# A change to a kernel

A Trainium2 kernel in Tile. Each change is traced through the code before it is run; then its result is given, and at the end why.

## The inputs

From the reference program:

~~~python
D_MODEL = 1024
BATCH = 1
SEQ = 1024
DEPTH = 2
CTX_LEN = 256
GRID_W = 64
ROPE_BASE = 10000.0
NORM_EPS = 1e-6
NEG_INF = -1e30
A_HEADS = 8
A_KV_HEADS = 2
A_HEAD_DIM = 64
A_WIDTH = A_HEADS * A_HEAD_DIM
A_KV_WIDTH = A_KV_HEADS * A_HEAD_DIM
WINDOW = 128
A_BLOCK = 128
B_GROUPS = 8
B_WIDTH = D_MODEL // 2
B_GROUP_DIM = B_WIDTH // B_GROUPS
CHUNK = 128
EVEN_MIX = A_WIDTH + B_WIDTH
EVEN_SPLITS = [A_WIDTH, A_WIDTH + A_KV_WIDTH, A_WIDTH + 2 * A_KV_WIDTH,
               A_WIDTH + 2 * A_KV_WIDTH + B_WIDTH, A_WIDTH + 2 * A_KV_WIDTH + 2 * B_WIDTH]
EVEN_IN = A_WIDTH + 2 * A_KV_WIDTH + 2 * B_WIDTH + EVEN_MIX
C_HEADS = 16
C_NOPE = 64
C_ROPE = 32
C_V = 64
Q_RANK = 256
KV_RANK = 128
C_WIDTH = C_HEADS * C_V
ODD_SPLITS = [Q_RANK, Q_RANK + KV_RANK, Q_RANK + KV_RANK + C_ROPE]
ODD_IN = Q_RANK + KV_RANK + C_ROPE + C_WIDTH
Q_BLOCK = 128
N_EVEN = (DEPTH + 1) // 2
N_ODD = DEPTH // 2
kernel_name = 'hybrid_dit_window_gmlp_mla'
_drawn_inputs = setup_inputs
def setup_inputs(seed: int = 0) -> dict:
    key = jax.random.key(seed)
    ks = jax.random.split(key, 24)
    f32 = jnp.float32
    def nrm(k, shape, s=1.0):
        return jax.random.normal(k, shape, f32) * s
    def w(k, shape, fan_in, g=1.0):
        return nrm(k, shape, g * fan_in ** -0.5)
    def gain(k, shape):
        return 1.0 + nrm(k, shape, 0.05)
    return {
        'x': nrm(ks[0], (BATCH, SEQ, D_MODEL)),
        'c': nrm(ks[1], (BATCH, D_MODEL)),
        'ctx': nrm(ks[2], (BATCH, CTX_LEN, D_MODEL)),
        'c_ctx': nrm(ks[3], (D_MODEL,)),
        'norm_g': gain(ks[4], (DEPTH, D_MODEL)),
        'w_ada': w(ks[5], (DEPTH, D_MODEL, 3 * D_MODEL), D_MODEL, 0.5),
        'b_ada': nrm(ks[6], (DEPTH, 3 * D_MODEL), 0.02),
        'w_in0': w(ks[7], (N_EVEN, D_MODEL, EVEN_IN), D_MODEL),
        'sink0': nrm(ks[8], (N_EVEN, A_HEADS), 0.5),
        'gm_ln_g': gain(ks[9], (N_EVEN, B_WIDTH)),
        'gm_ln_b': nrm(ks[10], (N_EVEN, B_WIDTH), 0.02),
        'gm_ws': w(ks[11], (N_EVEN, B_GROUPS, CHUNK, CHUNK), CHUNK),
        'gm_bs': 1.0 + nrm(ks[12], (N_EVEN, B_GROUPS, CHUNK), 0.02),
        'w_out0': w(ks[13], (N_EVEN, EVEN_MIX, D_MODEL), EVEN_MIX),
        'w_in1': w(ks[14], (N_ODD, D_MODEL, ODD_IN), D_MODEL),
        'q_norm': gain(ks[15], (N_ODD, Q_RANK)),
        'w_qb': w(ks[16], (N_ODD, Q_RANK, C_HEADS * (C_NOPE + C_ROPE)), Q_RANK),
        'kv_norm': gain(ks[17], (N_ODD, KV_RANK)),
        'w_kvb': w(ks[18], (N_ODD, KV_RANK, C_HEADS * (C_NOPE + C_V)), KV_RANK),
        'w_out1': w(ks[19], (N_ODD, C_WIDTH, D_MODEL), C_WIDTH),
        'final_g': gain(ks[20], (D_MODEL,)),
    }
def setup_inputs(seed=0):
    import zlib
    import numpy as np
    out = dict(_drawn_inputs(seed))
    spreads = {}
    factors = {'ctx': 6.076,
     'norm_g': 4.853,
     'b_ada': 4.366,
     'sink0': 8.0,
     'gm_ln_g': 8.0,
     'gm_ln_b': 8.0,
     'gm_bs': 8.0,
     'q_norm': 8.0,
     'w_qb': 3.225,
     'kv_norm': 8.0}
    for name, (base, spread) in spreads.items():
        noise = np.random.default_rng([zlib.crc32(name.encode()), seed]).standard_normal(out[name].shape)
        drawn = base * np.exp(spread * noise) if base else spread * noise
        out[name] = __import__('jax').numpy.asarray(drawn.astype(out[name].dtype))
    for name, factor in factors.items():
        out[name] = (out[name] * factor).astype(out[name].dtype)
    return out
~~~

## The kernel

This version passes the check below. Parts that the changes do not touch are left out, as marked.

~~~python
from contextlib import ExitStack
import concourse.bass as bass
import concourse.tile as tile
from concourse import mybir
from concourse.masks import make_identity
F32 = mybir.dt.float32
F32R = mybir.dt.float32r
BF16 = mybir.dt.bfloat16
AF = mybir.ActivationFunctionType
ALU = mybir.AluOpType
AX = mybir.AxisListType
PSUM = bass.MemoryType.PSUM
DRAM = bass.MemoryType.DRAM
P = 128
D = 1024
KC = D // P
TL = 1024
TC = 256
T = TL + TC
NT = T // P
NTL = TL // P
GROUPS = [(0, 512), (512, 512), (1024, 256)]
EPS = 1e-6
NEG = -1e30
PTS = 5
class Kernel:
    def __init__(self, tc, ins, out):
        self.tc = tc
        self.nc = tc.nc
        self.i = ins
        self.out = out
        self.n = 0
        self.loads = []
    def nm(self, s):
        self.n += 1
        return f"{s}_{self.n}"
    def pool(self, es, name, bufs=1, **kw):
        return es.enter_context(self.tc.tile_pool(name=name, bufs=bufs, **kw))
    def t(self, pool, shape, dt, tag, bufs=None):
        kw = {} if bufs is None else {"bufs": bufs}
        return pool.tile(shape, dt, tag=tag, name=self.nm(tag), **kw)
    def wide(self):
        return self.t(self.ps, [P, 1024], F32, "s", bufs=2)
    def bank(self):
        return self.t(self.ps, [P, 512], F32, "b", bufs=self.banks)
    def open_psum(self):
        self.es_ps = ExitStack()
        self.ps = self.pool(self.es_ps, "ps", space=PSUM)
        self.banks = 4
    def hi(self, eng, hi, src):
        nc = self.nc
        if eng == "A":
            nc.scalar.copy(hi, src)
        elif eng == "V":
            nc.vector.tensor_copy(hi, src)
        else:
            nc.gpsimd.tensor_copy(hi, src)
    def lo(self, eng, lo, src, hi):
        e = self.nc.vector if eng == "V" else self.nc.gpsimd
        e.tensor_tensor(lo, src, hi.bitcast(F32), op=ALU.subtract)
    def mm3(self, out, ah, al, bh, bl, start, stop):
        mm = self.nc.tensor.matmul
        mm(out, lhsT=ah, rhs=bh, start=start, stop=False)
        mm(out, lhsT=ah, rhs=bl, start=False, stop=False)
        mm(out, lhsT=al, rhs=bh, start=False, stop=stop)
    def rstd(self, v, n):
        nc = self.nc
        r = self.t(self.small, [P, n], F32, "rs_r", bufs=4)
        w = self.t(self.small, [P, n], F32, "rs_w", bufs=4)
        nc.gpsimd.tensor_tensor(r, v, self.mhalf[:, 0:n], op=ALU.pow)
        nc.vector.tensor_tensor(w, r, r, op=ALU.mult)
        nc.vector.tensor_tensor(w, w, v, op=ALU.mult)
        nc.vector.tensor_scalar(w, w, -0.5, 1.5, op0=ALU.mult, op1=ALU.add)
        nc.vector.tensor_tensor(r, r, w, op=ALU.mult)
        return r
    def rms(self, ss, n, width):
        v = self.t(self.small, [P, n], F32, "rs_v", bufs=4)
        self.nc.vector.tensor_scalar(v, ss, 1.0 / width, EPS, op0=ALU.mult, op1=ALU.add)
        return self.rstd(v, n)
    def load(self, out, src):
        ins = self.nc.sync.dma_start(out, src)
        for prev in self.loads[-2:]:
            self.tc.add_manual_dep(ins.ins, prev.name,
                                   mybir.DependencyInfo(mybir.DependencyClass.NoSync, mybir.DependencyReason.DATA),
                                   reason="load order")
        self.loads.append(ins.ins)
        return ins
    def raw(self, src, shape, load=None):
        r = self.t(self.rawp, [P, D], F32, "raw", bufs=2)
        n = 1
        for s in shape[1:]:
            n *= s
        v = r[:, 0:n]
        if len(shape) == 3:
            v = v.rearrange("p (a b) -> p a b", a=shape[1])
        (load or self.nc.sync.dma_start)(v, src)
        return v
    def wblock(self, pool, src, kc=KC, eng=("A", "G"), load=None):
        raw = self.raw(src, [P, kc, P], load)
        step = min(4, kc)
        out = []
        for k in range(0, kc, step):
            h = self.t(pool, [P, step, P], F32R, "w_hi", bufs=4)
            l = self.t(pool, [P, step, P], F32R, "w_lo", bufs=4)
            self.hi(eng[0], h, raw[:, k:k + step])
            self.lo(eng[1], l, raw[:, k:k + step], h)
            out += [(h[:, j], l[:, j]) for j in range(step)]
        return out
    def project(self, w, xh, xl, g0, gn):
        ps = self.bank()[:, 0:gn]
        for _ in self.project_steps(ps, w, xh, xl, g0, gn, len(w)):
            pass
        return ps
    def project_steps(self, ps, w, xh, xl, g0, gn, step):
        for k, (wh, wl) in enumerate(w):
            self.mm3(ps, wh, wl, xh[:, k, g0:g0 + gn], xl[:, k, g0:g0 + gn], k == 0, k == len(w) - 1)
            if k % step == step - 1 and k < len(w) - 1:
                yield
    def silu2(self, out, ps):
        nc = self.nc
        nc.scalar.activation(out, ps, AF.Tanh, scale=0.5)
        nc.vector.scalar_tensor_tensor(out, out, 1.0, ps, op0=ALU.add, op1=ALU.mult)
    def run(self):
        nc = self.nc
        with ExitStack() as es:
# ... lines 126 to 130 left out
            self.ident = cp.tile([P, P], F32, name="ident")
            make_identity(nc, self.ident)
            self.ones = cp.tile([P, 64], F32, name="ones")
            nc.vector.memset(self.ones, 1.0)
            self.identb = cp.tile([P, P], BF16, name="identb")
            nc.vector.tensor_copy(self.identb, self.ident)
            self.mhalf = cp.tile([P, 16], F32, name="mhalf")
            nc.vector.memset(self.mhalf, -0.5)
            self.m_prev = cp.tile([P, P], BF16, name="m_prev")
            self.m_next = cp.tile([P, P], BF16, name="m_next")
# ... lines 141 to 144 left out
            self.q_d = dr.tile([512, T], F32, name="q_d")
            self.u_d = dr.tile([512, T], F32, name="u_d")
            self.y_d = dr.tile([D, T], F32, name="y_d")
            self.c_d = dr.tile([D, TL], F32, name="c_d")
            self.x1_d = dr.tile([TL, D], F32, name="x1_d")
            self.g1_d = dr.tile([D, TL], F32, name="g1_d")
            self.pe_d = dr.tile([512, TL], F32, name="pe_d")
            self.s_d = dr.tile([8, 2, TL], F32, name="s_d")
            self.r_d = dr.tile([8, 2, TL], F32, name="r_d")
            self.gate_d = dr.tile([4, 2, 512], F32, name="gate_d")
            self.aT = [cp.tile([P, 2, KC], F32, name=f"aT{l}") for l in range(2)]
            self.sT = [cp.tile([P, 2, KC], F32, name=f"sT{l}") for l in range(2)]
# ... lines 157 to 162 left out
    def ada_setup(self, load):
        nc, i, cp = self.nc, self.i, self.cp
        cc = cp.tile([P, KC, 2], F32, name="cc")
        load(cc, i["ccT"])
        self.ng = cp.tile([P, 2, KC], F32, name="ng")
        load(self.ng, i["ngT"])
        self.bt = self.wap.tile([P, 3, 512], F32, name="bt", bufs=1)
        nc.gpsimd.memset(self.bt, 0.0)
        self.cs = cp.tile([P, KC, 32], F32, name="cs")
        nc.vector.memset(self.cs, 0.0)
        th = cp.tile([P, KC, 2], F32, name="cth")
# ... lines 174 to 176 left out
    def ada_step(self, bank, k, ps, load=None):
        nc, i = self.nc, self.i
        for h in range(2):
            wa = self.t(self.wap, [P, D], F32, "wa")
            layer, c0 = (bank, h * D) if bank < 2 else (h, 2 * D)
            (load or nc.sync.dma_start)(wa, i["w_ada"][layer, k * P:(k + 1) * P, c0:c0 + D])
            for g in (2 * h, 2 * h + 1):
                nc.tensor.matmul(ps[32 * g:32 * g + 32, 0:512], lhsT=self.cs[:, k, :],
                                 rhs=wa[:, (g % 2) * 512:(g % 2 + 1) * 512], start=k == 0, stop=k == KC - 1)
    def ada_end(self, bank, ps):
# ... lines 187 to 198 left out
        for r in range(2):
# ... lines 200 to 203 left out
            nc.vector.tensor_copy(v(self.sT[bank][:, r]), w(0))
    def gate_tile(self, pool, layer, r):
        g = self.t(pool, [P, 2, 512], F32, "gate_bc", bufs=1)
        for h in range(2):
            self.nc.sync.dma_start(g[:, h], self.gate_d[2 * layer + h, r].partition_broadcast(P))
        return g
    def layer0_in(self):
# ... lines 211 to 213 left out
        hh = hp.tile([P, KC, T], F32R, name="h0h")
        hl = hp.tile([P, KC, T], F32R, name="h0l")
# ... lines 216 to 220 left out
        self.vt = kp.tile([P, NT, P], F32, name="vt")
        self.kk = [[kp.tile([P, T], F32R, name=f"k{a}{b}") for a in "hl"] for b in range(2)]
# ... lines 223 to 226 left out
        def load(g0, gn):
            xs = []
            for j in range(gn // P):
                x = self.t(xp, [P, D], F32, "x", bufs=5)
                load_(x, i["xs"][g0 + j * P:g0 + (j + 1) * P, :])
                xs.append(x)
            return xs
        def norm(xs):
            n = len(xs)
            ss = self.t(self.small, [P, 4], F32, "ss")
            for j, x in enumerate(xs):
                junk = self.t(xp, [P, D], BF16, "junk", bufs=1)
                nc.scalar.activation(junk, x, AF.Square, accum_out=ss[:, j:j + 1])
            r = self.rms(ss[:, 0:n], n, D)
            for j in range(n):
                nc.vector.tensor_scalar_mul(xs[j], xs[j], r[:, j:j + 1])
        def flip(xs, c, tp):
            for j, x in enumerate(xs):
                nc.tensor.transpose(tp[:, j * P:(j + 1) * P], x[:, c * P:(c + 1) * P], self.ident)
            return tp
        def modulate(g0, gn, c, tp):
            rr = 0 if g0 < TL else 1
            hf = self.t(xp, [P, 512], F32, "hf", bufs=3)
            nc.scalar.activation(hf[:, :gn], tp[:, :gn], AF.Identity,
                                 bias=self.sT[0][:, rr, c:c + 1], scale=self.aT[0][:, rr, c:c + 1])
            self.hi("V", hh[:, c, g0:g0 + gn], hf[:, :gn])
            self.lo("V" if c % 2 else "G", hl[:, c, g0:g0 + gn], hf[:, :gn], hh[:, c, g0:g0 + gn])
# ... lines 254 to 281 left out
        ca = rp.tile([P, TL], F32, name="ca", bufs=1)
        sa = rp.tile([P, TL], F32, name="sa", bufs=1)
# ... lines 284 to 287 left out
        def qk(w, dst, g0, gn):
            ps = self.project(w, hh, hl, g0, gn)
            d = dst[:, g0:g0 + gn]
            nc.scalar.copy(d, ps)
            if g0 < TL:
                sh = self.t(xp, [P, 512], F32, "hf", bufs=3)
                nc.vector.stream_shuffle(sh, d, swap)
                nc.gpsimd.tensor_tensor(d, d, ca[:, g0:g0 + gn], op=ALU.mult)
                nc.vector.tensor_tensor(sh, sh, sa[:, g0:g0 + gn], op=ALU.mult)
                nc.vector.tensor_tensor(d, d, sh, op=ALU.add)
        ada = [(b, k) for b in (1, 2) for k in range(KC)]
        def ada_steps(n):
            for _ in range(n):
                if not ada:
                    return
                b, k = ada.pop(0)
                if k == 0:
                    self.ada_ps = self.bank()
                self.ada_step(b, k, self.ada_ps)
                if k == KC - 1:
                    self.ada_end(b, self.ada_ps)
# ... lines 309 to 338 left out
        sg = bp.tile([P, 4, T], F32, name="sg")
        es_m = ExitStack()
        mp = self.pool(es_m, "mp", bufs=2, side="right")
        vwh = mp.tile([P, KC, 640], F32R, name="vwh", bufs=1)
        vwl = mp.tile([P, KC, 640], F32R, name="vwl", bufs=1)
        wsT = mp.tile([P, 8, P], F32, name="wsT", bufs=1)
        lng = mp.tile([P, 512], F32, name="lng", bufs=1)
        lnb = mp.tile([P, 512], F32, name="lnb", bufs=1)
        bsb = mp.tile([P, 4, P], F32, name="bsb", bufs=1)
        nc.sync.dma_start(wsT, i["wsT"])
        nc.sync.dma_start(lng, i["ln_g"].partition_broadcast(P))
        nc.sync.dma_start(lnb, i["ln_b"].partition_broadcast(P))
        for hf in range(2):
            nc.sync.dma_start(bsb[64 * hf:64 * hf + 64], i["bs"][hf].partition_broadcast(64))
        for j in range(4):
            w = self.wblock(wp, i["w0"][j])
# ... lines 355 to 361 left out
        def spatial(t, z):
            tp = self.bank()
            for g in range(8):
                o = tp[64 * (g % 2):64 * (g % 2) + 64, (g // 2) * P:(g // 2 + 1) * P]
                nc.tensor.matmul(o, lhsT=z[:, g * 64:(g + 1) * 64], rhs=wsT[:, g], start=True, stop=True)
            tv = tp.rearrange("p (a b) -> p a b", a=4)
            nc.vector.tensor_tensor(tv, tv, bsb, op=ALU.add)
            u = sg[:, :, t * P:(t + 1) * P]
            nc.vector.tensor_tensor(u, u, tv, op=ALU.mult)
            nc.sync.dma_start(self.u_d[:, t * P:(t + 1) * P].rearrange("(a p) c -> p a c", p=P), u)
# ... lines 372 to 405 left out
        self.ya = {}
        def gate(j, kind):
            if kind == "a":
                w = wa0 if j == 0 else self.wblock(wp, i["w0"][13 + j])
# ... lines 410 to 414 left out
            for g0, gn in GROUPS:
# ... lines 416 to 428 left out
                yield
        for _ in gate(0, "a"):
            pass
        dense = (x for j, kind in ((0, "b"), (1, "a"), (1, "b"), (2, "a"), (2, "b"), (3, "a"), (3, "b"))
                 for x in gate(j, kind))
        closed = False
        for n, _ in enumerate(self.attention0(ap)):
# ... lines 436 to 442 left out
    def load_wo(self):
        self.es_wo = ExitStack()
        wop = self.pool(self.es_wo, "wo")
        self.woh = wop.tile([P, KC, D], F32R, name="woh")
        self.wol = wop.tile([P, KC, D], F32R, name="wol")
        for k in range(KC):
            raw = self.raw(self.i["w_out0"][k * P:(k + 1) * P, :], [P, D])
            self.hi("A", self.woh[:, k], raw)
            self.lo("G", self.wol[:, k], raw, self.woh[:, k])
    def attention0(self, ap):
        nc, i = self.nc, self.i
        scale = 64 ** -0.5
        nsink = ap.tile([P, 8], F32, name="nsink", bufs=1)
        nc.sync.dma_start(nsink, i["sink"].partition_broadcast(P))
        sink = ap.tile([P, 8], F32, name="sink", bufs=1)
        nc.vector.tensor_copy(sink, nsink)
        nc.vector.tensor_scalar_mul(nsink, nsink, -1.0)
        def queries(hp):
            qf = self.t(ap, [P, T], F32, "qf", bufs=1)
            nc.sync.dma_start(qf, self.q_d[hp * P:(hp + 1) * P, :])
            out = []
            for e in range(2):
                r, o = slice(64 * e, 64 * e + 64), slice(64 - 64 * e, 128 - 64 * e)
                qs = self.t(ap, [P, T], F32R, "qs", bufs=3)
                self.hi("A", qs[r], qf[r])
                self.lo("V", qs[o], qf[r], qs[r])
                out.append(qs)
            return out
# ... lines 471 to 503 left out
        def back(p, tiles):
            n = len(tiles)
            pt = self.t(ap, [P, 5, P], F32, "pt")
            for a in range(0, n, 4):
                m = min(4, n - a)
                tp = self.bank()
                for j in range(m):
                    nc.tensor.transpose(tp[:, j * P:(j + 1) * P], p[:, (a + j) * P:(a + j + 1) * P], self.ident)
                e = nc.scalar.copy if a == 0 else nc.vector.tensor_copy
                e(pt[:, a:a + m], tp[:, 0:m * P].rearrange("p (a b) -> p a b", a=m))
            return pt
        def av(hp, qt, pts, tiles, acc):
            o = (qt % 2) * P
            for j, kt in enumerate(tiles):
                for e in range(2):
                    nc.tensor.matmul(acc[64 * e:64 * e + 64, o:o + P],
                                     lhsT=self.vt[:, kt, (hp // 2) * 64:(hp // 2) * 64 + 64],
                                     rhs=pts[e][:, j], start=j == 0, stop=j == len(tiles) - 1)
            if qt % 2:
                cols = slice((qt - 1) * P, (qt + 1) * P)
                y = self.ya[hp][:, cols]
                nc.vector.scalar_tensor_tensor(y, acc[:, 0:2 * P], 0.5, y, op0=ALU.mult, op1=ALU.mult)
                nc.sync.dma_start(self.y_d[hp * P:(hp + 1) * P, cols], y)
        pend, pts, accs = [], {}, {}
        def finish(u):
            hp, qt, e, p, tiles = u
            pts[e] = back(p, tiles)
            if e == 1:
                if qt % 2 == 0:
                    accs[0] = self.bank()
                av(hp, qt, pts, tiles, accs[0])
# ... lines 535 to 548 left out
    def layer0_out(self):
# ... lines 550 to 553 left out
        def front(t):
            r = 0 if t < NTL else 1
            if r not in gates:
                gates[r] = self.gate_tile(op, 0, r)
            yf = self.t(op, [P, KC, P], F32, "yf")
            nc.sync.dma_start(yf, self.y_d[:, t * P:(t + 1) * P].rearrange("(k p) c -> p k c", p=P))
# ... lines 560 to 597 left out
        for t in range(NT):
            cur = (t, *front(t))
            if t == 0:
# ... lines 601 to 603 left out
                self.h1h = hp.tile([P, KC, T], F32R, name="h1h")
                self.h1l = hp.tile([P, KC, T], F32R, name="h1l")
# ... lines 606 to 611 left out
    def layer1_in(self):
# ... lines 613 to 615 left out
        self.qnh = lp.tile([P, 2, TL], F32R, name="qnh")
        self.qnl = lp.tile([P, 2, TL], F32R, name="qnl")
        self.kvh = lp.tile([P, T], F32R, name="kvh")
        self.kvl = lp.tile([P, T], F32R, name="kvl")
        self.pk = lp.tile([P, T], F32, name="pk")
        qn = lp.tile([P, 2], F32, name="qn")
        kn = lp.tile([P, 1], F32, name="kn")
# ... lines 623 to 625 left out
        cct = rp.tile([P, TL], F32, name="cct", bufs=1)
        sct = rp.tile([P, TL], F32, name="sct", bufs=1)
        def gates(js):
            for j in js:
                w = self.wblock(gp, i["w1g"][j])
                for g0, gn in GROUPS[:2]:
                    ps = self.project(w, self.h1h, self.h1l, g0, gn)
                    gg = self.t(gp, [P, 512], F32, "gg")
                    self.silu2(gg, ps)
                    nc.sync.dma_start(self.g1_d[j * P:(j + 1) * P, g0:g0 + gn], gg)
# ... lines 636 to 638 left out
        wh = ip.tile([P, KC, 416], F32R, name="w1h", bufs=1)
        wl = ip.tile([P, KC, 416], F32R, name="w1l", bufs=1)
# ... lines 641 to 705 left out
                transposes(*prev)
            prev = (g0, gn, toks)
        gates([2])
        transposes(*prev)
        es.close()
        def rope(g):
            w = self.wblock(gp, i["wq_p"][g], kc=2, eng=("V", "G"))
            for g0, gn in GROUPS[:2]:
                ps = self.project(w, self.qnh, self.qnl, g0, gn)
                c = slice(g0, g0 + gn)
                qp = self.t(rp, [P, 512], F32, "qp")
                nc.scalar.copy(qp, ps)
                sh = self.t(rp, [P, 512], F32, "qsh")
                nc.vector.stream_shuffle(sh, qp, swap)
                nc.gpsimd.tensor_tensor(qp, qp, cct[:, c], op=ALU.mult)
                nc.gpsimd.tensor_tensor(sh, sh, sct[:, c], op=ALU.mult)
                nc.gpsimd.tensor_tensor(qp, qp, sh, op=ALU.add)
                nc.sync.dma_start(self.pe_d[g * P:(g + 1) * P, c], qp)
        for j in range(4):
            if j < 2:
                gates([3 + j])
            rope(j)
        es_r.close()
        self.open_attention1()
        gates([5])
        self.prep_first()
        gates(range(6, 8))
        self.es_h1.close()
    def open_attention1(self):
        nc = self.nc
        self.es_c1 = ExitStack()
        k1 = self.pool(self.es_c1, "c1keep")
        self.kring = [[(k1.tile([P, T], F32R, name=f"kh0{e}"), k1.tile([P, T], F32R, name=f"kl0{e}"))
                       for e in range(2)]]
        self.vpool = [k1]
        self.es_c1t = ExitStack()
        self.c1 = self.pool(self.es_c1t, "c1temp", bufs=2)
        self.qpool = [self.c1]
        self.kpe(0)
    def kpe(self, par):
        for kh, kl in self.kring[par]:
            self.hi("A", kh[64:96], self.pk[64:96])
            self.lo("V", kl[64:96], self.pk[64:96], kh[64:96])
    def prep_first(self):
        self.v4, self.wq, self.pq = {}, {}, {}
        for p in (self.prep_v(0), self.prep_pair(0), self.prep_q(0, 0)):
            for _ in p:
                pass
    QG = 256
    def prep_v(self, g):
        nc, i, c1 = self.nc, self.i, self.c1
        yield
        cols = slice(g * 256, (g + 1) * 256)
        raw = self.raw(i["wkv_v"][:, cols], [P, 256])
        wvh = self.t(c1, [P, 256], F32R, "wvh", bufs=1)
        wvl = self.t(c1, [P, 256], F32R, "wvl", bufs=1)
        self.hi("A", wvh, raw)
        self.lo("V", wvl, raw, wvh)
        yield
        for a in range(0, NT, 2):
            tp = self.bank()
            for b in range(2):
                kt = slice((a + b) * P, (a + b + 1) * P)
                self.mm3(tp[:, b * 256:(b + 1) * 256], self.kvh[:, kt], self.kvl[:, kt], wvh, wvl, True, True)
            yield
            if a == 0:
                v4 = self.t(self.vpool[g % 2], [P, NT, 256], F32, "v4", bufs=1)
                self.v4[g] = v4
            nc.scalar.copy(v4[:, a:a + 2], tp.rearrange("p (a b) -> p a b", a=2))
            yield
    def prep_pair(self, hp):
        nc, i, c1 = self.nc, self.i, self.c1
        yield
        w = self.wblock(c1, i["wkv_k"][:, hp * P:(hp + 1) * P].unsqueeze(1), kc=1, eng=("V", "G"))
        self.wq[hp] = self.wblock(c1, i["wq_n"][hp], kc=2, eng=("V", "G"))
        yield
        ring = self.kring[hp % 2]
        kvh, kvl = self.kvh.unsqueeze(1), self.kvl.unsqueeze(1)
        for g0, gn in GROUPS:
            ps = self.project(w, kvh, kvl, g0, gn)
            yield
            c = slice(g0, g0 + gn)
            src = [ps[64 * e:64 * e + 64] for e in range(2)]
            for e in range(2):
                nc.scalar.copy(ring[e][0][0:64, c], src[e])
            for e in range(2):
                nc.vector.tensor_tensor(ring[e][1][0:64, c], src[e], ring[e][0][0:64, c].bitcast(F32), op=ALU.subtract)
            yield
    def prep_q(self, hp, qg):
        nc = self.nc
        pool = self.qpool[qg % len(self.qpool)]
        cols = slice(qg * self.QG, (qg + 1) * self.QG)
        pe = self.t(self.c1, [P, 2, self.QG], F32, "pe", bufs=2)
        nc.sync.dma_start(pe[64:96], self.pe_d[64 * hp:64 * hp + 64, cols].rearrange("(e p) c -> p e c", e=2))
        tp = self.bank()
        w = self.wq[hp]
        for k in range(2):
            self.mm3(tp[:, 0:self.QG], *w[k], self.qnh[:, k, cols], self.qnl[:, k, cols], k == 0, k == 1)
        yield
        qh = self.t(pool, [P, 2, self.QG], F32R, "qh", bufs=1)
        ql = self.t(pool, [P, 2, self.QG], F32R, "ql", bufs=1)
        src = [tp[64 * e:64 * e + 64, 0:self.QG] for e in range(2)]
        for e in range(2):
            nc.scalar.copy(qh[0:64, e], src[e])
        for e in range(2):
            nc.vector.tensor_tensor(ql[0:64, e], src[e], qh[0:64, e].bitcast(F32), op=ALU.subtract)
        self.hi("A", qh[64:96], pe[64:96])
        self.lo("G", ql[64:96], pe[64:96], qh[64:96])
        self.pq[(hp, qg)] = [(qh[:, e], ql[:, e]) for e in range(2)]
        yield
    def layer1_attention(self):
        nc, i = self.nc, self.i
        scale = 96 ** -0.5
        QG = self.QG
        self.es_c2 = ExitStack()
        self.k2 = k2 = self.pool(self.es_c2, "c2keep", side="right")
        self.kring.append([(k2.tile([P, T], F32R, name=f"kh1{e}"), k2.tile([P, T], F32R, name=f"kl1{e}"))
                           for e in range(2)])
        self.vpool.append(k2)
        self.wo1 = {}
        self.o1 = self.pool(self.es_c2, "o1", side="right")
        self.es_c2t = es = ExitStack()
        pp = self.pool(es, "ptp", bufs=PTS, side="right")
        c2 = self.pool(es, "c2temp", bufs=2, side="right")
        self.qpool.append(c2)
        self.kpe(1)
        self.es_ps.close()
        self.es_ps = ExitStack()
        self.ps = self.pool(self.es_ps, "psC", space=PSUM)
        self.banks = 2
        units = [(hp, qg, e) for hp in range(8) for qg in range(TL // QG) for e in range(2)]
        N = len(units)
        cur, pts, accs, folds = {}, {}, {}, {}
        def scores(n, a):
            hp, qg, e = units[n]
            (qh, ql), (kh, kl) = self.pq[(hp, qg)][e], self.kring[hp % 2][e]
            if a == 0:
                pts[n] = self.t(pp, [P, NT, QG], F32, "pt")
            s = self.t(self.ps, [P, 512], F32, "s", bufs=4)
            for b in range(2):
                c = slice((a + b) * P, (a + b + 1) * P)
                self.mm3(s[:, b * QG:(b + 1) * QG], kh[0:96, c], kl[0:96, c], qh[0:96], ql[0:96], True, True)
            nc.scalar.copy(pts[n][:, a:a + 2], s.rearrange("p (a b) -> p a b", a=2))
        def maxima(n, a):
            v = pts[n][:, a:a + 2]
            if a == 2:
                cur[n] = self.t(c2, [P, 2, QG], F32, "mx", bufs=2)
                nc.vector.tensor_tensor(cur[n], v, pts[n][:, 0:2], op=ALU.max)
            else:
                nc.vector.tensor_tensor(cur[n], v, cur[n], op=ALU.max)
            if a == NT - 2:
                nc.vector.tensor_tensor(cur[n][:, 0], cur[n][:, 0], cur[n][:, 1], op=ALU.max)
        def maximum(n):
            mx = cur[n]
            tp = self.t(self.ps, [P, 512], F32, "tm", bufs=1)
            for j in range(2):
                nc.tensor.transpose(tp[:, j * P:(j + 1) * P], mx[:, 0, j * P:(j + 1) * P], self.ident)
            st = self.t(c2, [P, 2], F32, "stC", bufs=2)
            nc.vector.reduce_max(st, tp[:, 0:QG].rearrange("p (a b) -> p a b", a=2), axis=AX.X)
            cur[n] = (tp, st)
        def spread(n):
            tp, st = cur[n]
            for j in range(2):
                nc.tensor.transpose(tp[:, QG + j * P:QG + (j + 1) * P], st[:, j:j + 1].broadcast_to([P, P]), self.ident)
            cur[n] = mb = self.t(c2, [P, QG], F32, "mb", bufs=2)
            nc.scalar.copy(mb, tp[:, QG:2 * QG])
        def shift(n, a):
            mv = cur[n].unsqueeze(1).broadcast_to([P, 2, QG])
            v = pts[n][:, a:a + 2]
            (nc.vector if a in SHIFT_V else nc.gpsimd).tensor_tensor(v, v, mv, op=ALU.subtract)
        def exponent(n, a, b):
            nc.scalar.activation(pts[n][:, a:b], pts[n][:, a:b], AF.Exp, scale=scale)
        def fold(n, eng):
            pt = pts[n]
            if eng == "V":
                folds[n, 0] = g = self.t(c2, [P, 2, QG], F32, "half", bufs=1)
                nc.vector.tensor_tensor(g, pt[:, 0:2], pt[:, 2:4], op=ALU.add)
                return
            folds[n] = f = self.t(c2, [P, 2, QG], F32, "fold", bufs=3)
            nc.gpsimd.tensor_tensor(f, pt[:, 6:8], pt[:, 8:10], op=ALU.add)
            nc.gpsimd.tensor_tensor(f, f, pt[:, 4:6], op=ALU.add)
            nc.gpsimd.tensor_tensor(f, f, folds.pop((n, 0)), op=ALU.add)
        def av(m, k0, k1):
            hp, qg, _ = units[2 * m]
            if k0 == 0:
                accs[m] = self.t(self.ps, [P, 512], F32, "acc", bufs=1)
            for kt in range(k0, k1):
                for e in range(2):
                    vc = ((2 * hp + e) % 4) * 64
                    nc.tensor.matmul(accs[m][64 * e:64 * e + 64, 0:QG], lhsT=self.v4[hp // 2][:, kt, vc:vc + 64],
                                     rhs=pts[2 * m + e][:, kt], start=kt == 0, stop=kt == NT - 1)
        def sums(m):
            for j in range(2):
                for e in range(2):
                    nc.tensor.matmul(accs[m][64 * e:64 * e + 64, QG:2 * QG], lhsT=self.ones, rhs=folds[2 * m + e][:, j],
                                     start=j == 0, stop=j == 1)
        def gated(m):
            hp, qg, _ = units[2 * m]
            acc = accs.pop(m)
            rows, cols = slice(hp * P, (hp + 1) * P), slice(qg * QG, (qg + 1) * QG)
            gt = self.t(c2, [P, QG], F32, "gt", bufs=2)
            nc.sync.dma_start(gt, self.g1_d[rows, cols])
            sm = self.t(c2, [P, QG], F32, "sm", bufs=1)
            nc.scalar.copy(sm, acc[:, QG:2 * QG])
            nc.sync.dma_start(self.s_d[hp, :, cols], sm[0:P:64])
            nc.vector.scalar_tensor_tensor(gt, acc[:, 0:QG], 0.5, gt, op0=ALU.mult, op1=ALU.mult)
            nc.sync.dma_start(self.c_d[rows, cols], gt)
        def invert(hp, c0, c1):
            n = (c1 - c0) // 64
            v = self.t(c2, [P, 16], F32, "rec", bufs=2)[:, 0:n]
            flat = lambda d: d[hp, :, c0:c1].rearrange("e (p c) -> e p c", c=n)
            for e in range(2):
                nc.sync.dma_start(v[64 * e:64 * e + 64], flat(self.s_d)[e])
            yield
            nc.vector.reciprocal(v, v)
            for e in range(2):
                nc.sync.dma_start(flat(self.r_d)[e], v[64 * e:64 * e + 64])
        K, V = (0, 1, 3, 5, 8, 9, 11, 13), (0, 2, 4, 6, 8, 10)
        def plan(n):
            s, hp = n % 16, n // 8
            if s == 0:
                self.values = self.prep_v(hp // 2 + 1) if hp < 6 else iter(())
            if s % 8 == 0 and hp < 7:
                self.pairs = self.prep_pair(hp + 1)
            out = []
            if s % 8 == 6:
                if hp < 7:
                    out.append(self.prep_q(hp + 1, 0))
            elif s % 2 == 0:
                out.append(self.prep_q(hp, s % 8 // 2 + 1))
            if s in K and hp < 7:
                out.append(self.pairs)
            if s in V:
                out.append(self.values)
            return out
        SHIFT_V = (6, 8, 4)
        preps, inv = [], []
        E = mybir.EngineType
        with self.tc.manual_schedule(engines={E.PE, E.Activation, E.DVE, E.Pool}):
            for n in range(N + 5):
                m = (n - 3) // 2
                odd = n % 2
                work = 0 <= m < N // 2
                new, old = n < N, 1 <= n <= N
                if new:
                    scores(n, 0)
                    scores(n, 2)
                if old:
                    maximum(n - 1)
                if new:
                    maxima(n, 2)
                if odd and m > 0:
                    sums(m - 1)
                for p in preps:
                    next(p, None)
                if odd and m > 0:
                    gated(m - 1)
                    for v in inv:
                        next(v, None)
                    if m % 4 == 0 and m < N // 2:
                        inv.append(invert(m // 4 - 1, 0, TL))
                    elif m > 28:
                        inv.append(invert(7, (m - 29) * 256, (m - 28) * 256))
                    next(inv[-1], None) if inv else None
                if new:
                    scores(n, 4)
                    scores(n, 6)
                if old:
                    spread(n - 1)
                    for a in (6, 8, 4, 2, 0):
                        shift(n - 1, a)
                if new:
                    scores(n, 8)
                    for a in (4, 6, 8):
                        maxima(n, a)
                if old:
                    exponent(n - 1, 6, 10)
                    exponent(n - 1, 4, 6)
                    exponent(n - 1, 0, 4)
                if 2 <= n <= N + 1:
                    fold(n - 2, "V")
                    fold(n - 2, "G")
                preps = plan(n) if new else []
                for p in preps:
                    next(p, None)
                if work:
                    av(m, *((0, 5) if odd else (5, NT)))
                if n == N - 3:
                    self.es_c1t.close()
                    self.es_wx = ExitStack()
                    self.wxp = self.pool(self.es_wx, "wx")
                if N - 6 <= n < N + 1:
                    self.load_wo1((0, 1, 2, 5, 6, 3, 4)[n - N + 6])
                if n == N:
                    self.out_load()
                if n == N + 1:
                    self.out_split(pp)
            for v in inv:
                next(v, None)
            self.load_wo1(7)
        self.es_ps.close()
        self.open_psum()
    def load_wo1(self, k):
        ring = [t for r in self.kring for t in r]
        if k in (0, 1):
            h, l = ring[k]
        elif k in (3, 4):
            h, l = ring[k - 1]
        else:
            pool, tag, bufs = {2: (self.vpool[0], "v4", 1), 7: (self.vpool[1], "v4", 1)}.get(k) or (self.wxp, "wx", 2)
            w = self.t(pool, [P, 2, D], F32R, tag, bufs=bufs)
            h, l = w[:, 0], w[:, 1]
        h, l = h[:, 0:D], l[:, 0:D]
        raw = self.raw(self.i["w_out1"][k * P:(k + 1) * P, :], [P, D])
        self.hi("A", h, raw)
        self.lo("G" if k in (0, 1, 2) else "V", l, raw, h)
        self.wo1[k] = (h, l)
    def y_load(self, pool, t):
        nc = self.nc
        yf = self.t(pool, [P, KC, P], F32, "yf")
        nc.sync.dma_start(yf, self.c_d[:, t * P:(t + 1) * P].rearrange("(k p) c -> p k c", p=P))
        rt = self.t(pool, [P, KC, P], F32, "rt", bufs=1)
        for e in range(2):
            nc.sync.dma_start(rt[64 * e:64 * e + 64], self.r_d[:, e, t * P:(t + 1) * P].partition_broadcast(64))
        return yf, rt
    def y_split(self, yf, rt, yh, yl):
        self.nc.vector.tensor_tensor(yf, yf, rt, op=ALU.mult)
        self.hi("A", yh, yf)
        self.lo("V", yl, yf, yh)
    def out_load(self):
        nc = self.nc
        self.y0 = self.y_load(self.o1, 0)
        self.gate1 = self.gate_tile(self.o1, 1, 0)
    def out_split(self, pool):
        w = self.t(pool, [P, 2, KC, P], F32R, "pt")
        self.yhl0 = w[:, 0], w[:, 1]
        self.y_split(*self.y0, *self.yhl0)
    def layer1_out(self):
        nc, i = self.nc, self.i
        ORDER = (0, 1, 2, 5, 6, 3, 4, 7)
        gate = self.gate1
        def project(yh, yl):
            ps = self.wide()
            for h in range(2):
                cols = slice(h * 512, (h + 1) * 512)
                for n, k in enumerate(ORDER):
                    wh, wl = self.wo1[k]
                    self.mm3(ps[:, cols], yh[:, k], yl[:, k], wh[:, cols], wl[:, cols], n == 0, n == KC - 1)
            return ps
        ps = project(*self.yhl0)
        self.es_c2t.close()
        es = ExitStack()
        op = self.pool(es, "out1", bufs=2)
        fg = op.tile([P, D], F32, name="fg", bufs=1)
        nc.sync.dma_start(fg, i["final_g"].partition_broadcast(P))
        for t in range(NTL):
            if t:
                y = self.y_load(op, t)
                yh = self.t(op, [P, KC, P], F32R, "yh")
                yl = self.t(op, [P, KC, P], F32R, "yl")
                self.y_split(*y, yh, yl)
                ps = project(yh, yl)
            x = self.t(op, [P, D], F32, "x", bufs=2)
            nc.sync.dma_start(x, self.x1_d[t * P:(t + 1) * P, :])
            ss = self.t(self.small, [P, 2], F32, "ss1")
            for h in range(2):
                cols = slice(h * 512, (h + 1) * 512)
                nc.vector.tensor_tensor(ps[:, cols], ps[:, cols], gate[:, h], op=ALU.mult)
                nc.vector.tensor_tensor(x[:, cols], x[:, cols], ps[:, cols], op=ALU.add)
                nc.scalar.activation(ps[:, cols], x[:, cols], AF.Square, accum_out=ss[:, h:h + 1])
            nc.vector.tensor_tensor(ss[:, 0:1], ss[:, 0:1], ss[:, 1:2], op=ALU.add)
            r = self.rms(ss[:, 0:1], 1, D)
            o = self.t(op, [P, D], F32, "o", bufs=2)
            nc.vector.scalar_tensor_tensor(o, x, r[:, 0:1], fg, op0=ALU.mult, op1=ALU.mult)
            nc.sync.dma_start(self.out[t * P:(t + 1) * P, :], o)
        es.close()
        self.es_c2.close()
        self.es_wx.close()
        self.es_c1.close()
        self.es_l1.close()
def _layout(inputs):
    import numpy as np
    g = {k: np.asarray(v) for k, v in inputs.items()}
    a = {}
    a["xs"] = np.concatenate([g["x"][0], g["ctx"][0]], axis=0)
    col = lambda v: v.reshape(KC, P).T
    a["ccT"] = np.stack([col(g["c"][0]), col(g["c_ctx"])], axis=-1)
    a["ngT"] = np.stack([col(g["norm_g"][0]), col(g["norm_g"][1])], axis=1)
    b = g["b_ada"].reshape(2, 6, 512)
    banks = [[b[0, j] for j in range(4)], [b[1, j] for j in range(4)], [b[0, 4], b[0, 5], b[1, 4], b[1, 5]]]
    a["bada"] = np.stack([np.stack([np.stack([rows[j] for rows in banks])] * 2) for j in range(4)])
    a["w_ada"] = g["w_ada"]
    w = g["w_in0"][0]
    starts = ([768 + 128 * j for j in range(4)] + [1792 + 512 + 128 * j for j in range(4)] + [512]
              + [128 * j for j in range(4)] + [1792 + 128 * j for j in range(4)])
    blk = lambda m, s, kc: m[:, s:s + P].reshape(kc, P, P).transpose(1, 0, 2)
    a["w0"] = np.stack([blk(w, s, KC) for s in starts])
    a["wv"] = np.concatenate([w[:, 640:768], w[:, 1280:1792]], axis=1).reshape(KC, P, 640)
    a["wsT"] = g["gm_ws"][0].transpose(2, 0, 1)
    a["ln_g"] = g["gm_ln_g"][0]
    a["ln_b"] = g["gm_ln_b"][0]
    a["bs"] = g["gm_bs"][0].reshape(4, 2, P).transpose(1, 0, 2)
    a["sink"] = g["sink0"][0]
    a["w_out0"] = g["w_out0"][0]
    w = g["w_in1"][0]
    a["w1a"] = w[:, 0:416]
    a["w1g"] = np.stack([blk(w, 416 + 128 * j, KC) for j in range(8)])
    a["qnT"] = g["q_norm"][0].reshape(2, P).T
    a["kvnT"] = g["kv_norm"][0].reshape(1, P).T
    w = g["w_qb"][0].reshape(256, 16, 96)
    wn = w[:, :, 0:64].reshape(256, 1024)
    wp = w[:, :, 64:96].reshape(256, 512)
    a["wq_n"] = np.stack([blk(wn, 128 * j, 2) for j in range(8)])
    a["wq_p"] = np.stack([blk(wp, 128 * j, 2) for j in range(4)])
    w = g["w_kvb"][0].reshape(128, 16, 128)
    a["wkv_k"] = w[:, :, 0:64].reshape(128, 1024)
    a["wkv_v"] = w[:, :, 64:128].reshape(128, 1024)
    a["w_out1"] = g["w_out1"][0]
    a["final_g"] = g["final_g"]
    tok = np.arange(TL)
    pos = np.stack([tok // 64, tok % 64]).astype(np.float32)
    for names, hd in ((("ca", "sa"), 64), (("cc", "sc"), 32)):
        half = hd // 4
        dim = np.arange(P) % hd
        inv = (10000.0 ** (-np.arange(half, dtype=np.float32) / np.float32(half))).astype(np.float32)
        ang = pos[dim // (2 * half)] * inv[dim % half][:, None]
        sign = np.where(dim % (2 * half) < half, -1.0, 1.0).astype(np.float32)[:, None]
        a[names[0]] = np.cos(ang).astype(np.float32)
        a[names[1]] = (np.sin(ang) * sign).astype(np.float32)
    return {k: np.ascontiguousarray(v, dtype=np.float32) for k, v in a.items()}
def kernel(**inputs):
    import numpy as np
    import concourse.bacc as bacc
    from concourse.bass_utils import run_bass_kernel_spmd
    nc = bacc.Bacc("TRN2", target_bir_lowering=False, num_devices=1)
    arrays, ins = {}, {}
    for name, a in _layout(inputs).items():
        arrays[f"in_{name}_dram"] = a
        ins[name] = nc.dram_tensor(f"in_{name}_dram", a.shape, mybir.dt.from_np(a.dtype), kind="ExternalInput").ap()
    out = nc.dram_tensor("out_0_dram", (TL, D), F32, kind="ExternalOutput").ap()
    with tile.TileContext(nc, schedule_with_timeline_sim=True) as tc:
        Kernel(tc, ins, out).run()
    r = run_bass_kernel_spmd(nc, [arrays], core_ids=[0])
    return r.results[0]["out_0_dram"].reshape(1, TL, D)
~~~

## The check

Each version is built for the chip and then run in the instruction-level simulator with its race detector on. The run must end, and the outputs must be finite and agree with the reference within bounds. A version can fail by a data race, a semaphore race, a deadlock, NaN or inf, wrong values, a read of memory that it has not written, or a refusal by the build. The simulator fills memory that was never written with NaN and refuses most reads of bytes that still belong to an earlier tile. Tile gives a tile its slot at its first write; tiles of one tag take their slots in the order in which the code first writes them, while other ready work may be reordered; a deadlock over slots is found when the kernel is built.

## Change 1, to the kernel above

~~~diff
--- before.py
+++ after.py
@@ -903,16 +903,16 @@
             hp, qg, _ = units[2 * m]
             acc = accs.pop(m)
             rows, cols = slice(hp * P, (hp + 1) * P), slice(qg * QG, (qg + 1) * QG)
-            gt = self.t(c2, [P, QG], F32, "gt", bufs=2)
+            gt = self.t(k2, [P, QG], F32, "gt", bufs=2)
             nc.sync.dma_start(gt, self.g1_d[rows, cols])
-            sm = self.t(c2, [P, QG], F32, "sm", bufs=1)
+            sm = self.t(k2, [P, QG], F32, "sm", bufs=1)
             nc.scalar.copy(sm, acc[:, QG:2 * QG])
             nc.sync.dma_start(self.s_d[hp, :, cols], sm[0:P:64])
             nc.vector.scalar_tensor_tensor(gt, acc[:, 0:QG], 0.5, gt, op0=ALU.mult, op1=ALU.mult)
             nc.sync.dma_start(self.c_d[rows, cols], gt)
         def invert(hp, c0, c1):
             n = (c1 - c0) // 64
-            v = self.t(c2, [P, 16], F32, "rec", bufs=2)[:, 0:n]
+            v = self.t(k2, [P, 16], F32, "rec", bufs=2)[:, 0:n]
             flat = lambda d: d[hp, :, c0:c1].rearrange("e (p c) -> e p c", c=n)
             for e in range(2):
                 nc.sync.dma_start(v[64 * e:64 * e + 64], flat(self.s_d)[e])
@@ -999,10 +999,10 @@
                 if n == N:
                     self.out_load()
                 if n == N + 1:
-                    self.out_split(pp)
+                    self.out_split()
+            self.load_wo1(7)
             for v in inv:
                 next(v, None)
-            self.load_wo1(7)
         self.es_ps.close()
         self.open_psum()
     def load_wo1(self, k):
@@ -1035,15 +1035,13 @@
     def out_load(self):
         nc = self.nc
         self.y0 = self.y_load(self.o1, 0)
-        self.gate1 = self.gate_tile(self.o1, 1, 0)
-    def out_split(self, pool):
-        w = self.t(pool, [P, 2, KC, P], F32R, "pt")
+    def out_split(self):
+        w = self.t(self.wxp, [P, 2, KC, P], F32R, "y0", bufs=1)
         self.yhl0 = w[:, 0], w[:, 1]
         self.y_split(*self.y0, *self.yhl0)
     def layer1_out(self):
         nc, i = self.nc, self.i
         ORDER = (0, 1, 2, 5, 6, 3, 4, 7)
-        gate = self.gate1
         def project(yh, yl):
             ps = self.wide()
             for h in range(2):
@@ -1056,9 +1054,11 @@
         self.es_c2t.close()
         es = ExitStack()
         op = self.pool(es, "out1", bufs=2)
+        gate = self.gate_tile(op, 1, 0)
         fg = op.tile([P, D], F32, name="fg", bufs=1)
-        nc.sync.dma_start(fg, i["final_g"].partition_broadcast(P))
         for t in range(NTL):
+            if t == 1:
+                nc.sync.dma_start(fg, i["final_g"].partition_broadcast(P))
             if t:
                 y = self.y_load(op, t)
                 yh = self.t(op, [P, KC, P], F32R, "yh")
~~~

### Trace

1. The diff, hunk by hunk.
 - `gated`: `gt` (2 slots of 1 KiB) and `sm` (1 slot of 1 KiB) move from pool `c2` to `k2`; tags and shapes are unchanged.
 - `invert`: `rec` (2 slots of 64 B) moves from `c2` to `k2`.
 - End of the attention loop: `self.out_split(pp)` becomes `self.out_split()`, and `self.load_wo1(7)` moves ahead of the last `for v in inv`.
 - `out_load`: the `self.gate1` load goes away.
 - `out_split`: an 8 KiB tile moves from `pp` tag `pt` to `self.wxp` tag `y0`, bufs=1.
 - `layer1_out`: `gate` is loaded from `gate_d` into `op` after `es_c2t.close()`. The DMA into `fg` moves into the token loop under `if t == 1:`.

2. Are the moved names bound, and do the slots live long enough? `self.k2 = k2 = self.pool(self.es_c2, "c2keep", side="right")` runs before the closures are defined. Neither `gated` nor `invert` shadows `k2`, and `bufs=2` is passed per tile. `k2` closes at `self.es_c2.close()`, after the output loop, so the slots outlive their users. Each `gt` is filled by its DMA, multiplied in place, then stored to `c_d`. `sm` is written by `nc.scalar.copy` before the DMA of `sm[0:P:64]`. `rec` is filled by two DMAs on partitions 0–63 and 64–127 before `reciprocal`. Writers still precede readers.

3. Does the reordered tail form a cycle? N = 64 and n runs to 68. `av(31, ...)` is issued at n = 65 and 66, `sums(31)` and `gated(31)` at n = 67. At n = 67, m = 32, so `invert(7, 768, 1024)` is started there, and its second half runs after the loop. `load_wo1(7)` takes tag `v4` of `vpool[1]`, whose last readers are the matmuls of n = 66, already earlier on the PE queue. The Activation copy waits for those and for the raw DMA; the DVE subtraction waits for that copy; the last `reciprocal` follows on DVE. Its inputs come from `s_d`, stored at n = 67. Nothing earlier waits on the reciprocal, so no cycle forms.

4. Does `y0` exist when written, and are its inputs ready? `self.wxp` opens at n = 61 and `out_split` runs at n = 65. `load_wo1` puts only k = 5 and k = 6 into tag `wx`; `y0` is a separate tag. `out_load` at n = 64 reads columns 0:128 of `c_d` and `r_d`. For hp 7, `gated(28)` ran at n = 61; `invert(7, 0, 256)` started at n = 61 and was finished at n = 63. All are issued before the load, and the DRAM tiles carry the dependencies. `self.hi("A", yh, yf)` and the subtraction fill both halves of `y0` before `project` reads them.

5. Space, since `wx` grows to 16384 + 8192 = 24576 bytes where `c1temp` held 18432.
 - Left, printed tiles: constants about 3072, raw 8192, layer-1 keep 31808, `c1keep` 30720, `wx` 24576; sum 98368.
 - Right: `k2` 30720 + 2048 + 1024 + 128 = 33920; `o1` now 8192; `pp` 51200; `c2` now 18496; sum 111808.
 - Total 210176, plus the pool `small`, whose full list of tags is partly left out.
 - The Trainium skill's SBUF page gives about 208 KiB usable, 212992 bytes, so roughly 2800 bytes remain for `small` and unseen tiles. The printed `rs_*` tags need at most 768 bytes. On the printed lines it fits, though narrowly.

6. After `es_c2t.close()`, `op` holds gate 4096, fg 4096, yf 8192, rt 4096, yh 8192, yl 8192, x 8192, o 8192 = 53248. Left 98368 + 53248 and right 42112 make 193728, below the limit. `op` reaches into bytes of the closed `c2` and `pp`; Tile's release dependencies hold its writes until those readers finish.

7. Is the gate complete before its read? `gate_tile(op, 1, 0)` writes `g[:, 0]` and `g[:, 1]` by two DMAs ahead of the loop. The first read is `gate[:, h]` at t = 0, so the dependency is recorded. The lines of `ada_end` that write `gate_d` are partly left out; the change does not alter them. No remaining printed line reads `self.gate1`.

8. Who writes `fg` before its first reader? The tile is declared by `fg = op.tile([P, D], F32, name="fg", bufs=1)`, which writes nothing. Trip t = 0: `if t == 1:` is false, so no DMA is issued; `if t:` is false too, and `ps` is the projection from before the loop. The body goes on through `x`, the squares and `r`, then reaches `nc.vector.scalar_tensor_tensor(o, x, r[:, 0:1], fg, op0=ALU.mult, op1=ALU.mult)`. That line has no condition and reads all 4096 bytes per partition of `fg`. Trip t = 1 issues the only DMA into `fg`; trips 2 to 7 read loaded data.

9. Can scheduling move the load ahead of that read? In program order the read comes first and the write second, so the dependency between them, where tracked, is write-after-read. It keeps the DMA behind the t = 0 multiply. At the read the tile has had no first write and therefore no slot of its own; any bytes there are either never written or belong to closed `c2` or `pp` tiles. Nothing printed supplies `final_g` to rows 0–127 of the output.

10. Weighing: the pool moves, the tail order and the gate close by their lines, and the space total fits on what is printed. The `fg` read at t = 0 is certain on every schedule, since its sole writer comes one trip later. The forecast is a read of a tile that has not been written; NaN in the output or a builder stop would only be another face of that read.

Verdict before the run: it reads memory that it has not written, or goes out of bounds (chance of passing: 3 in 100).

### Result

The version read memory that it had not written, or went out of bounds.

~~~text
RuntimeError: Attempt to read data for sbuf tensor fg_14531 (id: 1518) accessed memory that's potentially conflicting with
  - qsh_1190_7562 (line 41, 
~~~

## Trying a fix

Step 8 found this fault: `fg_14531` is the `fg` it shows unwritten at t = 0. The cut message names `qsh_1190_7562`, likely an old `rope` tile under those bytes. The repair must issue the load before the first multiply; changing the condition keeps it inside the loop.

~~~diff
--- before.py
+++ after.py
@@ -1058,5 +1058,5 @@
         fg = op.tile([P, D], F32, name="fg", bufs=1)
         for t in range(NTL):
-            if t == 1:
+            if t == 0:
                 nc.sync.dma_start(fg, i["final_g"].partition_broadcast(P))
             if t:
~~~

With `if t == 0:` the only DMA into `fg` precedes every multiply that reads it, so Tile can order each read after that write. No tile or byte is added, and the build already accepted this layout. The remaining risk is a fault that the stop at t = 0 hid in later trips, whose tile uses the change leaves alone. That risk is small. Chance of passing: 95 in 100.

The patched version passed the check.

The pass confirms that `fg` is loaded before the multiply of t = 0 reads it, and the other parts of the change passed with it, though no run tested any hunk alone; the patched version was not run on a chip. The patch cures the fault without adding a wait beyond the needed one. It gives up only the delay of this load to trip 1.

## Why change 1 failed

The deciding rule comes from the check's text: the simulator refuses most reads of bytes that still belong to an earlier tile, and a tile gets its slot at its first write. A DMA issued after a read in program order cannot supply that read. The original kernel was protected by loading `fg` before the loop.

By the code a chip would be harmed too: output rows 0 to 127 would be scaled by leftover bytes instead of `final_g`.

The trace in hindsight. Step 8 decided it, and its order of events holds.

Step 9 is false in one place: "either never written or belong to closed `c2` or `pp` tiles" omits `qsh`, which `rope` takes from `rp` and which the message names. Its statement that the tile has no slot of its own agrees with the check's rule.

Recounting gives 98368, 111808, 210176, 53248 and 193728, as in steps 5 and 6. Step 5 rested on left-out tiles of `small`, and step 7 on left-out lines of `ada_end`. The patched version keeps the moved tiles, the tail order and the gate load, so its pass settles the doubts of steps 2 to 7 for the check.

To carry over. When the load of a tile is moved inside a loop under a trip test, run the trips by hand from trip 0 and confirm that the load is issued before the first read that is reached.
